# A change to a kernel

A Trainium2 kernel in raw Bass. Each change is traced through the code before it is run; then its result is given, and at the end why.

## The inputs

From the reference program:

~~~python
D_MODEL = 1024
BATCH = 1
SEQ = 256
DEPTH = 1
MIX_WIDTH = D_MODEL
POOL_WIDTH = MIX_WIDTH // 2
POOL_WINDOWS = (2, 4, 8, 16)
N_POOL_GROUPS = len(POOL_WINDOWS)
POOL_GROUP_DIM = POOL_WIDTH // N_POOL_GROUPS
ATTN_WIDTH = MIX_WIDTH - POOL_WIDTH
HEAD_DIM = 64
N_ATTN_HEADS = ATTN_WIDTH // HEAD_DIM
DILATED_BRANCHES = ((128, 1), (512, 4), (2048, 16))
ATTN_BLOCK = 128
IN_WIDTH = POOL_WIDTH + 3 * ATTN_WIDTH
N_REL_BUCKETS = 32
REL_MAX_EXACT = N_REL_BUCKETS // 2
REL_MAX_DISTANCE = 2048
N_EXPERTS = 32
TOP_K = 4
D_EXPERT = D_MODEL
SWIGLU_LIMIT = 7.0
SWIGLU_ALPHA = 1.702
MOE_BLOCK = 128
PLE_DIM = 256
NORM_EPS = 1e-6
NEG_INF = -1e30
DEPTH_2 = 2
N_A_LAYERS = DEPTH_2 // 2
N_B_LAYERS = DEPTH_2 - N_A_LAYERS
LRU_WIDTH = D_MODEL
LRU_HEADS = 8
LRU_BLOCK = LRU_WIDTH // LRU_HEADS
CONV_WIDTH = 4
LRU_C = 8.0
ATTN_HEADS = 16
ATTN_HEAD_DIM = 64
ATTN_WIDTH_2 = ATTN_HEADS * ATTN_HEAD_DIM
Q_BLOCK = 128
PEER_HEADS = 8
PEER_NKEYS = 128
PEER_TOPK = 16
PEER_QDIM = 256
def setup_inputs(seed=0):
    out = dict(first_inputs(seed))
    for name, value in second_inputs(seed + 1).items():
        if name != "x":
            out[name + "_2"] = value
    return out
def setup_inputs(seed=0):
    import zlib
    import numpy as np
    out = dict(_drawn_inputs(seed))
    spreads = {}
    factors = {'b_gate_up': 8.0,
     'b_down': 8.0,
     'g_ple': 6.614,
     'norm_mix_2': 5.139,
     'a_b_r_2': 8.0,
     'a_b_i_2': 8.0,
     'kv_norm_2': 14.609,
     'norm_ffn_2': 35.966,
     'norm_ple_2': 64.0,
     'final_norm_2': 8.045}
    for name, (base, spread) in spreads.items():
        noise = np.random.default_rng([zlib.crc32(name.encode()), seed]).standard_normal(out[name].shape)
        drawn = base * np.exp(spread * noise) if base else spread * noise
        out[name] = __import__('jax').numpy.asarray(drawn.astype(out[name].dtype))
    for name, factor in factors.items():
        out[name] = (out[name] * factor).astype(out[name].dtype)
    return out
~~~

## The kernel

This version passes the check below. Parts that the changes do not touch are left out, as marked.

~~~python
from contextlib import ExitStack
import numpy as np
import concourse.bass as bass
import concourse.mybir as mybir
F32 = mybir.dt.float32
F32R = mybir.dt.float32r
BF16 = mybir.dt.bfloat16
I32 = mybir.dt.int32
U32 = mybir.dt.uint32
ACT = mybir.ActivationFunctionType
ALU = mybir.AluOpType
AX_X = mybir.AxisListType.X
P = 128
T = 256
D = 1024
DT = D // P
TT = T // P
W = DT * T
# ... lines 19 to 38 left out
ROWS = 10
ROW = 2 * D
# ... lines 41 to 48 left out
BIG = 16 * ROW
# ... lines 50 to 56 left out
ASK, ASK_COPY, SCORE, SCORE_KEEP = (45, 49), (49, 53), (49, 53), (50, 54)
TOKENS, CHOOSE = 54, 51
TAIL_TICKS = 9
# ... lines 60 to 66 stand in the diff
C_INV = 6 * P
C_COLS = C_INV + 4 * PAD
PARAMS = {}
# ... lines 70 to 87 left out
    hot = (bucket(np.maximum(dist, 0))[None, :] == np.arange(32)[:, None]).astype(np.float32)
    return base, np.ascontiguousarray(np.broadcast_to(mask, (P, SPAN))), hot
def plan():
# ... lines 91 to 97 stand in the diff
            ("ask0_", 8), ("keys0_", 1), ("ask1_", 8), ("keys1_", 1))),
    ):
        first[name] = n
        n += chunks
# ... lines 102 to 108 stand in the diff
    return now
def by_tanh(f, t):
    return 1 <= f <= TT and t // SHARES in TANH_UNITS
class Tally:
    def __init__(self, eng, sem):
        self.eng, self.sem, self.n, self.turns = eng, sem, 0, 0
    def mark(self, ins):
        ins.then_inc(self.sem, 1)
        self.n += 1
        return self.n
    def wait(self, n=None):
        self.eng.wait_ge(self.sem, self.turns + (self.n if n is None else n))
    def link(self, ins):
        self.mark(ins)
        self.wait()
    def enter(self, turn, per, begin=0):
# ... lines 125 to 128 left out
def program(nc, io, out):
    first = plan()
    with ExitStack() as ctx:
        def sb(name, shape, dt=F32):
            return ctx.enter_context(nc.sbuf_tensor(name, shape, dt))
        def sem(name):
            return ctx.enter_context(nc.semaphore(name))
        big = sb("big", [P, BIG])
        ring = sb("ring", [P, RING, SLOT])
        xT = sb("xT", [P, W])
        hT = sb("hT", [P, W])
        mT = sb("mT", [P, W])
# ... lines 141 to 146 left out
        ps = ctx.enter_context(nc.psum_tensor("ps", [P, 8, BANK], F32))
# ... lines 148 to 155 left out
        def tile(buf, c, n=T):
            return buf[:, c * n:(c + 1) * n]
        def half(bank, e):
            return ps[:, bank + e // 2, (e % 2) * T:(e % 2 + 1) * T]
        w_loaded = [sem(f"w_loaded{k}") for k in range(RING)]
        w_used = sem("w_used")
        x_loaded = [sem(f"x_loaded{k}") for k in range(4)]
        con_loaded, par_loaded = sem("con_loaded"), sem("par_loaded")
        attn_loaded, bias_loaded = sem("attn_loaded"), sem("bias_loaded")
        x_ready, h_ready = sem("x_ready"), sem("h_ready")
        sq_ready, ss_done, rms_ready = sem("sq_ready"), sem("ss_done"), sem("rms_ready")
        eps_ready, p_loaded = sem("eps_ready"), sem("p_loaded")
        dve_step, act_step = sem("dve_step"), sem("act_step")
        names = (
# ... lines 170 to 174 left out
            "gate_ready conv_ready yg_ready lam_in lam_exp ri_ready lru_exp lru_e lru_sqrt gated_ready "
            "pq_ready scores_kept tok_ready idx_ready cv_ready cv_exp dots_ready gelu_ready coef_ready "
            "diags_ready rows_used x_turned x_kept xk_ready rms_kept hs_ready h_turned hd_act hd_dve gate_kept "
            "k_copied k_turned k2_ready v2_ready q_copied q_turned q2_ready "
            "z_done ln_ready spm_ready rc_done arg_ready w_exp a_ready o_done o_ready tile_done scored sq_tile ss_tile rt_tile gates_done sums_in sq_summed root_turned col_ready early_used late_used "
            "out_ready out_stored moe_step gu_used dn_used"
        ).split()
        S = {n: sem(n) for n in names}
# ... lines 183 to 188 stand in the diff
        TAIL = MOE_CHUNKS * MOE_COLS
        tail = big[:, TAIL:BIG]
        q1, k1, v1 = (tail[:, k * 1024:(k + 1) * 1024] for k in range(3))
# ... lines 192 to 199 left out
        prob = [hT[:, k * SPAN:(k + 1) * SPAN] for k in range(2)]
        probT = [hT[:, (2 + k) * SPAN:(3 + k) * SPAN] for k in range(2)]
# ... lines 202 to 215 left out
        m_x = tail[:, 0:MW]
        m_h2 = tail[:, 1024:1024 + MW]
        m_gu = tail[:, 2048:3072]
# ... lines 219 to 225 stand in the diff
        sq_sums = small[:, 2048:2048 + T]
        w_ri = big[:, (ROWS - 1) * ROW:ROWS * ROW]
        CHAIN = ROWS * ROW
        at = lambda a, n: big[:, CHAIN + a:CHAIN + a + n]
        k2, v2, q2 = at(0, 2 * D), at(2 * D, 2 * D), at(4 * D, D)
        scr, gatebuf = at(5 * D, D), at(6 * D, D)
        a_buf, sp_buf, w_buf, spm_buf = at(7 * D, D), at(8 * D, D), at(9 * D, D), at(10 * D, 4 * P)
        pq2 = at(7 * D, 2 * D)
        early = [at(k * D, D) for k in (0, 1, 2, 3, 4, 7, 8, 9, 10, 11)]
        late = early
# ... lines 236 to 244 stand in the diff
        def narrow(bank, c):
# ... lines 246 to 254 stand in the diff
            return buf.rearrange("p (c t) -> p c t", c=DT)[:, 4 * b:4 * b + 4, tt * P:(tt + 1) * P]
        sv, si, sif = small[:, 0:32], small[:, 32:64].bitcast(U32), small[:, 64:96]
        cand, cand2, p_tmp = small[:, 96:352], small[:, 352:608], small[:, 608:736]
# ... lines 258 to 265 left out
        def rows(n):
            return big[:, n % ROWS * ROW:(n % ROWS + 1) * ROW]
# ... lines 268 to 289 left out
        def _(sync):
# ... lines 291 to 293 left out
            def load(n, src, cols=SLOT, rows=P):
                free(n)
                sync.dma_start(ring[0:rows, n % RING, 0:cols], src).then_inc(w_loaded[n % RING], 16)
            def dense(seg, w, halves=1):
                for h in range(halves):
                    for c in range(DT):
                        load(first[seg] + h * DT + c, w[c * P:(c + 1) * P, h * SLOT:(h + 1) * SLOT])
# ... lines 301 to 303 left out
            def gate_up(e, n=None):
                for k in range(0, GU_CHUNKS, 2):
                    if n is not None:
                        sync.wait_ge(S["gu_used"], n * GU_CHUNKS + (k + 2 - GU_CHUNKS))
                    sync.dma_start(moe_pair(k), io["w_gate_up"][e, k // 2, :, :]).then_inc(moe_loaded[k // 2], 16)
# ... lines 309 to 314 left out
            def last_down(n):
                for k in range(0, DN_CHUNKS, 2):
                    sync.wait_ge(S["gu_used"], n * GU_CHUNKS + (k + 2))
                    sync.dma_start(moe_pair(k), io["w_down"][EXPERTS - 1, k // 2, :, :]).then_inc(moe_loaded[k // 2], 16)
# ... lines 319 to 329 left out
            def x_part(k):
                sync.dma_start(tile(xT, k, 512), io["x"][:, k * 512:(k + 1) * 512]).then_inc(x_loaded[k], 16)
# ... lines 332 to 335 left out
            sync.dma_start(par[:, :], io["params"]).then_inc(par_loaded, 16)
# ... lines 337 to 341 left out
            sync.dma_start(con[:, :], io["consts"]).then_inc(con_loaded, 16)
            w_in(2)
            sync.dma_start(cmask, io["reach"]).then_inc(attn_loaded, 16)
            sync.dma_start(hot, io["hot"]).then_inc(attn_loaded, 16)
            sync.dma_start(relb, io["rel_bias"]).then_inc(attn_loaded, 16)
            for n in range(3, DT):
                w_in(n)
            sync.dma_start(moe_bias, io["b_gate_up"]).then_inc(bias_loaded, 16)
            sync.dma_start(r_bias, io["b_router"].partition_broadcast(P)).then_inc(bias_loaded, 16)
# ... lines 351 to 356 left out
            load(first["w_router"], io["w_router"], DT * EXPERTS)
            load(first["b_down"], io["b_down"], rows=EXPERTS)
            sync.dma_start(pT[:, :], io["p0"]).then_inc(p_loaded, 16)
            for c in range(2):
                load(first["proj0"] + c, io["w_ple_proj"][c * P:(c + 1) * P, :])
# ... lines 362 to 368 left out
                    expert_weights(level)
            first_gate(range(PLE_EARLY, DT))
# ... lines 371 to 380 stand in the diff
                c, z = k % DT, k // DT
                sync.dma_start(early[k], io["w_kv"][c * P:(c + 1) * P, z * SLOT:(z + 1) * SLOT]).then_inc(early_loaded, 16)
            dense("wqa", io["peer_w_q"][0], 2)
            def ple_chain(q):
                if q == 0:
                    sync.wait_ge(w_used, first["proj0"] + 2)
                    sync.dma_start(pT[:, :], io["p2"][0]).then_inc(p_loaded, 16)
                for c in range(2):
                    load(first[f"proj_{q}"] + c, io["ple_w_proj"][0][c * P:(c + 1) * P, :])
                dense(f"ple_{q}", io["ple_w_gate"][0])
            w, keys = io["peer_w_q"][1], io["sub_keys"][1]
# ... lines 392 to 404 left out
            sync.dma_start(pT[:, :], io["p2"][1]).then_inc(p_loaded, 16)
# ... lines 406 to 410 left out
            sync.dma_start(hd2, io["final_row"].partition_broadcast(P)).then_inc(bias_loaded, 16)
# ... lines 412 to 418 left out
        def _(pe):
# ... lines 420 to 428 left out
            def dense(n, src, bank, ready=None, at=0, between=None, cs=range(DT)):
                for c in cs:
                    if ready is not None:
                        pe.wait_ge(ready, at + c + 1)
                    w = chunk(n + c - cs[0])
                    for e in range(DT):
                        last = pe.matmul(half(bank, e), w[:, e * P:(e + 1) * P], src(c),
                                         start=(c == 0 and e % 2 == 0), stop=(c == DT - 1), skip_group_check=True)
                    last.then_inc(w_used, 1)
                    if between:
                        between(c)
            hsrc = lambda c: tile(hT, c)
            msrc = lambda c: tile(mT, c)
# ... lines 442 to 450 left out
            for c in range(DT):
                pe.wait_ge(h_ready, c + 1)
# ... lines 453 to 460 left out
            def scores(h):
                lo = 64 * (h % 2)
                q, k = tile(q1, h // 2), tile(k1, h // 2)
                if h == 0:
                    pe.wait_ge(S["qk_ready"], 2)
                    pe.wait_ge(S["u_copied"], 6)
                if h >= 2:
                    pe.wait_ge(S["prob_ready"], h - 1)
                pe.matmul(ps[:, 4 + h % 2, 0:P], q[lo:lo + DH, 0:P], k[lo:lo + DH, 0:P], start=True, stop=True)
                pe.matmul(ps[:, 4 + h % 2, P:SPAN], q[lo:lo + DH, P:T], k[lo:lo + DH, 0:T], start=True, stop=True)\
                    .then_inc(S["score_done"], 1)
# ... lines 472 to 692 left out
            def one_tile(seg, src, tt, bank, cs=range(DT), ready=None, at=0, between=()):
                for c in cs:
                    if ready is not None:
                        pe.wait_ge(ready, at + c + 1)
                    w = chunk(first[seg] + c)
                    for e in range(DT):
                        last = pe.matmul(ps[:, bank + e // 4, (e % 4) * P:(e % 4 + 1) * P], w[:, e * P:(e + 1) * P],
                                         src(c)[:, tt * P:(tt + 1) * P], start=(c == 0 and e % 4 == 0),
                                         stop=(c == DT - 1), skip_group_check=True)
                    if tt:
                        last.then_inc(w_used, 1)
                    elif c == DT - 1:
                        last.then_inc(S["tile_done"], 1)
                    for after, piece in between:
                        if c == after:
                            piece()
            def tile_sums(j):
                tt = j % TT
                pe.wait_ge(S["sq_summed"], j - FINAL + 1)
                pe.matmul(ps[:, sums_bank[j], 0:P], ones, sq_sums[:, tt * P:(tt + 1) * P], start=True, stop=True)\
                    .then_inc(S["ss_tile"], 1)
# ... lines 714 to 720 left out
            def gate_inputs(k, tt):
# ... lines 722 to 724 left out
                last.then_inc(S["gates_done"], 1)
            def plain_sums(j):
                tt = j % TT
                pe.wait_ge(S["sq_tile"], 2 * j + 2)
                pe.wait_ge(x_ready, 8)
# ... lines 730 to 740 left out
            one_tile("ple0", hsrc, 1, 6, ready=h_ready, at=2 * DT, between=[(3, lru_sums)])
            one_tile("a_x", hsrc, 0, 4, ready=h_ready, at=3 * DT, between=[(3, lambda: weighted_sums(LRU + 1))])
            one_tile("a_x", hsrc, 1, 6, ready=h_ready, at=4 * DT,
                     between=[(2, lambda: tile_sums(FINAL)), (3, lambda: tile_sums(FINAL + 1))])
# ... lines 745 to 751 left out
                for k in range(2):
                    pe.wait_ge(S["ri_ready"], (k + 1) * DT)
                    gate_inputs(k, 1)
# ... lines 755 to 763 stand in the diff
                blocks = lambda c: slice(c * P, (c + 1) * P)
                def ple_chunk(k):
                    if q < TT:
# ... lines 767 to 770 left out
                def stationary(seg, src, bank, cs):
                    for c in cs:
                        w = ple_chunk(2 + c) if seg == "ple_" else chunk(first[f"{seg}{q}"] + c)
                        for z in range(2):
                            last = pe.matmul(ps[:, bank + z, :], src[:, blocks(c)], w[:, z * BANK:(z + 1) * BANK],
                                             start=(c == 0), stop=(c == DT - 1), skip_group_check=True)
                        last.then_inc(ple_used if seg == "ple_" else w_used, 1)
                def key_value(z, src, bank, cs):
                    for c in cs:
# ... lines 780 to 796 left out
                def turn(i, bank):
                    pe.wait_ge(S["hs_ready"], turn_no(q, i) + 1)
                    turned(scr, bank).then_inc(S["h_turned"], 1)
# ... lines 800 to 812 left out
                if q == LAST:
                    if t == TURN:
                        pe.wait_ge(S["xk_ready"], update(q, 0) + 1)
                        turned(xk[:, tt * D:(tt + 1) * D], A).then_inc(S["h_turned"], 1)
# ... lines 817 to 848 left out
                if t == KEY_TURN:
                    pe.wait_ge(S["k_copied"], 2 * q + 2)
                    turned(scr, B).then_inc(S["k_turned"], 1)
# ... lines 852 to 855 left out
                if t == QUERY_TURN:
                    pe.wait_ge(S["q_copied"], 2 * q + 2)
                    pe.wait_ge(S["v2_ready"], 2 * q + 2)
                    turned(scr, A).then_inc(S["q_turned"], 1)
                for g in range(GROUPS):
# ... lines 861 to 874 left out
                    if t == HEADS + GROUP * g + SUMS:
# ... lines 876 to 878 left out
                        for b in range(2):
                            z = ps[:, bank + b, 0:2 * n * P].rearrange("p (i j t) -> p i j t", i=2, j=n)
                            two_heads = slice(2 * b, 2 * b + 2)
                            last = pe.matmul(z[:, :, tt, :], ntri, spm[:, two_heads, :], start=False, stop=True,
                                             skip_group_check=True)
                            if tt:
                                pe.matmul(z[:, :, 0, :], ntri, sp_all[:, two_heads, 0, :], start=False, stop=True,
                                          skip_group_check=True)
                                last = pe.matmul(z[:, :, 0, :], nones, spm[:, two_heads, :], start=False, stop=True,
                                                 skip_group_check=True)
# ... lines 889 to 904 left out
                for z in range(2):
                    if two(ASK[z]):
                        if t == ASK[0]:
                            gained(2, 4, 4)
                        if t == ASK[1]:
                            pe.wait_ge(S["pq_ready"], 8 + 4 * q + 2)
# ... lines 911 to 917 left out
                if t == SCORE[1]:
                    pe.wait_ge(S["pq_ready"], 8 + 4 * q + 4)
# ... lines 920 to 929 left out
            def scores(z, tt):
                pe.wait_ge(S["pq_ready"], 4 * z + 2 * tt + 2)
                for hp in range(8):
                    last = pe.matmul(ps[:, score_bank(z, tt) + hp // 4, (hp % 4) * P:(hp % 4 + 1) * P],
                                     asked(z, tt)[:, hp * P:(hp + 1) * P], keys0[z][:, hp * P:(hp + 1) * P],
                                     start=True, stop=True)
                last.then_inc(S["scored"], 1)
# ... lines 937 to 949 left out
            def picks(f, t):
                for k in range(f * PHASE + t * SHARE, f * PHASE + (t + 1) * SHARE):
                    pe.wait_ge(S["diags_ready"], k + 1)
                    for z in range(2):
                        last = pe.matmul(ps[:, out_bank(f) + z, :], diagonal(k),
                                         rows(k)[:, D + z * BANK:D + (z + 1) * BANK],
                                         start=(k % PHASE == 0), stop=((k + 1) % PHASE == 0), skip_group_check=True)
                    last.then_inc(S["rows_used"], 1)
            def first_queries(g, cs):
                for c in cs:
# ... lines 960 to 991 stand in the diff
                    if t == begin and tt == 1:
                        pe.wait_ge(S["idx_ready"], PH // 2)
                    if begin <= t < begin + DT:
                        one_tile("wqb", hsrc, tt, ask_bank(1, tt), cs=[t - begin])
                    if t == begin + DT + 1:
                        scores(1, tt)
# ... lines 998 to 1014 left out
        def _(act):
            step = Tally(act, act_step)
            def squares(k):
                for j in range(4):
                    if k:
                        act.wait_ge(x_ready, 4 * (k - 1) + j + 1)
                    else:
                        act.wait_ge(x_loaded[j], 16)
                    act.activation(tile(mT, j, 512), tile(xT, j, 512), ACT.Square).then_inc(sq_ready, 1)
# ... lines 1024 to 1029 left out
            for b in range(2):
                act.copy(tile(k1, b, 512), ps[:, 4 + b, :]).then_inc(S["qk_ready"], 1)
            def exps(h):
                act.wait_ge(S["biased"], h + 1)
                n = stat1[:, 6 * (h % 8):6 * (h % 8) + 6]
                p = prob[h % 2]
                act.activation(p[:, 0:P], p[:, 0:P], ACT.Exp, bias=n[:, 0:1], accum_out=n[:, 2:3])
                act.activation(p[:, P:SPAN], p[:, P:SPAN], ACT.Exp, bias=n[:, 1:2], accum_out=n[:, 3:4])\
                    .then_inc(S["prob_exp"], 1)
            def copy_pt(h):
# ... lines 1040 to 1042 left out
                act.copy(probT[h % 2], ps[:, 6, 0:SPAN]).then_inc(S["pt_ready"], 1)
# ... lines 1044 to 1049 left out
            for g in range(4):
                act.activation(tile(mT, g), half(0, g), ACT.Copy, scale=col("pool_scale", g)).then_inc(S["mix_ready"], 1)
# ... lines 1052 to 1059 left out
            for j in range(4):
                act.wait_ge(x_ready, j + 1)
                act.activation(tile(mT, j, 512), tile(xT, j, 512), ACT.Square).then_inc(sq_ready, 1)
            act.wait_ge(ss_done, 2)
            act.activation(rs[:, 0:T], ps[:, 7, 0:T], ACT.Sqrt, scale=1.0 / D, bias=eps[:, 0:1]).then_inc(rms_ready, 1)
# ... lines 1065 to 1074 left out
            def expert_pass(level):
                base = EXPERTS * level
                def gathered(n):
                    act.wait_ge(S["gathered"], n + 1)
                    act.copy(m_x, ps[:, G_X, :]).then_inc(S["xg_ready"], 1)
                def outputs(n):
# ... lines 1081 to 1083 left out
                    act.copy(m_y, ps[:, G_Y, :]).then_inc(S["ytok_ready"], 1)
                def gates_out(n):
# ... lines 1086 to 1088 left out
                    act.copy(m_gateT, ps[:, G_Y, 0:T]).then_inc(S["gates_copied"], 1)
# ... lines 1090 to 1094 left out
                def gate_up_out(n):
# ... lines 1096 to 1098 left out
                    act.copy(tile(m_gu, 0, BANK), ps[:, G_GU, :]).then_inc(S["gu_copied_act"], 1)
# ... lines 1100 to 1129 left out
            def tile_squares(buf, tt, at):
                for b in range(2):
                    act.wait_ge(x_ready, at + 2 * tt + b + 1)
                    act.activation(of_tile(buf, b, tt), of_tile(xT, b, tt), ACT.Square).then_inc(S["sq_tile"], 1)
            def tile_root(j):
                tt = j % TT
                bias = eps[:, 1:2] if LRU <= j < FINAL else eps[:, 0:1]
                act.wait_ge(S["ss_tile"], j + 1)
                act.activation(rs[:, tt * P:(tt + 1) * P], ps[:, sums_bank[j], 0:P], ACT.Sqrt, scale=1.0 / D, bias=bias)\
                    .then_inc(S["rt_tile"], 1)
            def tile_gates(tt):
                if tt:
                    used_through(act, "ple0", 8)
                else:
                    act.wait_ge(S["tile_done"], 1)
# ... lines 1145 to 1154 left out
            for tt in range(TT):
                tile_gates(tt)
                tile_squares(mT, tt, 8)
                tile_root(LRU + tt)
            tile_root(FINAL)
            tile_root(FINAL + 1)
            for tt in range(TT):
                for k, name in enumerate(("b_r", "b_i")):
                    act.wait_ge(S["gates_done"], 2 * tt + k + 1)
                    for h in range(DT):
                        act.activation(tile(lru[2 + k], h)[:, tt * P:(tt + 1) * P], narrow(2 * k, h), ACT.Sigmoid,
# ... lines 1166 to 1168 left out
            for h in range(DT):
                act.activation(tile(lru[4], h), tile(lru[2], h), ACT.Exp, scale=sp[:, 72 + h:73 + h])
                act.activation(tile(lru[5], h), tile(lru[2], h), ACT.Tanh, scale=sp[:, 80 + h:81 + h])\
# ... lines 1172 to 1178 stand in the diff
                else:
                    act.wait_ge(S["tile_done"], 3)
                for b in range(2):
                    act.activation(of_tile(lru[1], b, tt), ps[:, 4 + 2 * tt + b, :].rearrange("p (c t) -> p c t", c=4),
                                   ACT.Gelu_apprx_tanh).then_inc(S["yg_ready"], 1)
            def chain(q, t):
                tt, A, B = q % TT, pair_a(q), pair_b(q)
                n = tt + 1
                x = xk[:, tt * D:(tt + 1) * D]
# ... lines 1188 to 1190 left out
                def square(i):
                    m = update(q, i)
                    act.wait_ge(S["xk_ready"], m + 1)
                    step.link(act.activation(scr, x, ACT.Square, accum_out=ss[:, m:m + 1]))
# ... lines 1195 to 1230 left out
                if t == KEY_COPY:
# ... lines 1232 to 1235 left out
                    for z in range(2):
                        act.copy(halves(scr, z), ps[:, B + z, :]).then_inc(S["k_copied"], 1)
                if t == KEY_KEEP:
                    act.wait_ge(S["k_turned"], q + 1)
                    for z in range(2):
                        act.copy(halves(k2[:, tt * D:(tt + 1) * D], z), ps[:, B + z, :]).then_inc(S["k2_ready"], 1)
# ... lines 1242 to 1246 left out
                if t == QUERY_KEEP:
                    act.wait_ge(S["q_turned"], q + 1)
                    for z in range(2):
                        act.copy(halves(q2, z), ps[:, A + z, :]).then_inc(S["q2_ready"], 1)
                for g in reversed(range(GROUPS)):
# ... lines 1252 to 1266 left out
                    if t == HEADS + GROUP * g + KEEP:
                        act.wait_ge(S["o_done"], no + 1)
                        act.copy(gatebuf[:, 2 * g * P:2 * (g + 1) * P], ps[:, bank, 0:2 * P]).then_inc(S["o_ready"], 1)
# ... lines 1270 to 1273 left out
                for z in range(2):
                    if t == ASK_COPY[z]:
                        used_through(act, f"ask{z}_{q}", 8)
                        for b in range(2):
                            act.copy(halves(pq2[:, z * D:(z + 1) * D], b), ps[:, A + b, :]).then_inc(S["pq_ready"], 1)
                    if t == SCORE_KEEP[z]:
                        used_through(act, f"keys{z}_{q}", 1)
                        act.wait_ge(S["idx_ready"], PH * (q + 2))
                        for b in range(2):
                            act.copy(tile(mT, 2 * z + b, BANK), ps[:, B + b, :]).then_inc(S["scores_kept"], 1)
# ... lines 1284 to 1299 stand in the diff
                act.wait_ge(S["cv_ready"], n + 1)
                u = n % UNITS
                e = cv[:, u * PTOP:(u + 1) * PTOP]
                act.activation(e, e, ACT.Exp, bias=p_nmax[:, u:u + 1], accum_out=p_sum[:, u:u + 1])\
                    .then_inc(S["cv_exp"], 1)
            def share(f, t):
# ... lines 1306 to 1308 left out
                at = slice(k % PICKS, k % PICKS + SHARE)
# ... lines 1310 to 1313 left out
                act.wait_ge(S["coef_ready"], n + 1)
                for k in range(n * SHARE, (n + 1) * SHARE):
                    if k >= DIAGS:
# ... lines 1317 to 1330 stand in the diff
                    for n, piece in chosen(f, t):
# ... lines 1332 to 1341 stand in the diff
                        act.wait_ge(S["x_turned"], tt + 1)
                        for z in range(2):
                            act.copy(xk[:, tt * D + z * BANK:tt * D + (z + 1) * BANK], ps[:, 4 + z, :])\
# ... lines 1345 to 1350 left out
        def _(dve):
            step = Tally(dve, dve_step)
            link, mark = step.link, step.mark
            def norm(k, gains, dsts=(hT,), sem_=h_ready):
# ... lines 1355 to 1360 left out
            def add_to_x(seg, chunks):
                used_through(dve, seg, chunks)
                for b in range(4):
                    dve.tensor_tensor(tile(xT, b, 512), ps[:, b, :], tile(xT, b, 512), ALU.add).then_inc(x_ready, 1)
# ... lines 1365 to 1367 left out
            for c in range(DT):
                dve.wait_ge(x_loaded[c // 2], 16)
                dve.tensor_scalar(tile(hT, c), tile(xT, c), col("g_mix", c), None, ALU.mult).then_inc(S["u_ready"], 1)
# ... lines 1371 to 1375 left out
            for c in range(DT):
                dve.tensor_tensor(tile(mT, c), tile(hT, c), rs[:, T:2 * T], ALU.mult).then_inc(h_ready, 1)
# ... lines 1378 to 1431 left out
            for c in range(DT):
                dve.wait_ge(x_ready, c // 2 + 1)
                dve.tensor_scalar(tile(hT, c), tile(xT, c), col("g_ffn", c), None, ALU.mult).then_inc(S["u_ready"], 1)
# ... lines 1435 to 1462 left out
            def routed_gates():
                for tt in range(TT):
# ... lines 1465 to 1471 left out
                    for k in range(1, TOP_K):
                        ins = dve.scalar_tensor_tensor(gm, hot_k(k), gate[:, k:k + 1], gm, op0=ALU.mult, op1=ALU.add)
# ... lines 1474 to 1565 left out
            for tt in range(TT):
                for b in range(2):
                    dve.tensor_tensor(of_tile(xT, b, tt), wide_tile(G_OUT, b, tt), of_tile(xT, b, tt), ALU.add)\
                        .then_inc(x_ready, 1)
# ... lines 1570 to 1576 stand in the diff
                tt = j % TT
                here, at = slice(tt * P, (tt + 1) * P), slice(T + tt * P, T + (tt + 1) * P)
                dve.wait_ge(S["rt_tile"], j + 1)
                link(dve.reciprocal(rs[:, at], rs[:, here]))
                for c in range(DT):
                    dst = xT if move_x else hT
                    ins = dve.scalar_tensor_tensor(tile(dst, c)[:, here], tile(xT, c)[:, here], gain(c), rs[:, at],
                                                   op0=ALU.mult, op1=ALU.mult)
                    if not move_x:
                        ins.then_inc(h_ready, 1)
                    elif c % 4 == 3:
                        ins.then_inc(x_ready, 1)
            def gated_embed(tt):
                for b in range(2):
# ... lines 1591 to 1593 left out
                    dve.tensor_tensor(of_tile(xT, b, tt), m, of_tile(xT, b, tt), ALU.add).then_inc(x_ready, 1)
# ... lines 1595 to 1625 left out
            def conv(tt):
                here = slice(tt * P, (tt + 1) * P)
                if tt:
                    used_through(dve, "a_x", 8)
                else:
                    dve.wait_ge(S["tile_done"], 2)
# ... lines 1632 to 1636 left out
                for back in range(1, CONV):
                    w = lambda c: col("conv_w", (3 - back) * DT + c)
                    for c in range(DT):
                        step.wait(marks[c])
                        if tt:
                            begin = tile(lru[0], c)[:, P:P + back]
# ... lines 1643 to 1645 left out
                        ins = dve.scalar_tensor_tensor(rest, narrow(4 + 2 * tt, c)[:, 0:P - back], w(c), rest,
                                                       op0=ALU.mult, op1=ALU.add)
                        if back < CONV - 1:
                            marks[c] = mark(ins)
# ... lines 1650 to 1659 left out
            for b in range(4):
                dve.wait_ge(S["ri_ready"], 3 * DT + 2 * b + 2)
                mark(dve.tensor_tensor(tile(lru[3], b, 512), tile(lru[3], b, 512), tile(lru[0], b, 512), ALU.mult))
# ... lines 1663 to 1697 stand in the diff
                link(dve.match_replace(tmp, vals[:, 0:8], src, -3e38))
                link(dve.max(vals[:, 8:16], tmp))
                link(dve.max_index(idx[:, 8:16], vals[:, 8:16], tmp))
# ... lines 1701 to 1707 stand in the diff
                    src = mT[:, hp * P:(hp + 1) * P]
                at = slice(half_ * PTOP, (half_ + 1) * PTOP)
                top16(sv[:, at], si[:, at], src, p_tmp)
            def best_pairs(n):
                u = n % UNITS
                vals = cv[:, u * PTOP:(u + 1) * PTOP]
                mark(dve.tensor_copy(sif, si))
# ... lines 1715 to 1736 left out
            def choose(n, piece):
                if piece < 2:
                    best_keys(n, piece)
                elif piece == 2:
                    best_pairs(n)
                else:
                    rows_of(n)
            def share(f, t):
# ... lines 1745 to 1749 left out
                for k in range(n * SHARE, (n + 1) * SHARE):
                    dve.wait_ge(rows_loaded[k % ROWS], 16 * (k // ROWS + 1))
                    r = rows(k)[:, 0:D]
                    ins = dve.scalar_tensor_tensor(r, r, 1.0, tok, op0=ALU.mult, op1=ALU.mult,
# ... lines 1754 to 1784 left out
            def chain(q, t):
# ... lines 1786 to 1791 left out
                def add(bank):
                    for z in range(2):
                        ins = dve.tensor_tensor(halves(x, z), ps[:, bank + z, :], halves(x, z), ALU.add)
# ... lines 1795 to 1800 left out
                def scale(i):
                    dve.tensor_scalar(scr, x, rms(i), None, ALU.mult).then_inc(S["hs_ready"], 1)
# ... lines 1803 to 1820 left out
                if t == GATED:
                    for z in range(2):
                        dve.wait_ge(S["gate_kept"], 2 * q + z + 1)
                        link(dve.tensor_tensor(halves(gatebuf, z), ps[:, B + z, :], halves(gatebuf, z), ALU.mult))
                        ins = dve.tensor_tensor(halves(x, z), halves(gatebuf, z), halves(x, z), ALU.add)
# ... lines 1826 to 1838 left out
                if t == VALUE_KEEP:
                    used_through(dve, f"kv{q}", 16 if q else 16 - EARLY)
                    for z in range(2):
                        dve.tensor_copy(halves(v2[:, tt * D:(tt + 1) * D], z), ps[:, A + z, :]).then_inc(S["v2_ready"], 1)
# ... lines 1843 to 1860 left out
                if t == ADD3:
                    used_through(dve, f"bo{q}", 8)
                    add(A)
                if t == SCALE3:
# ... lines 1865 to 1873 stand in the diff
                    if f:
                        chain(f - 1, t)
            for t in range(TAIL_TICKS):
                chain(3, t)
        @block.gpsimd
        def _(pool):
# ... lines 1880 to 1889 left out
                pool.dma_start(dst[:, P:SPAN], skew[:, P - 1:P - 1 + T]).then_inc(S["toep_loaded"], 16)
            for n in range(2 * UNITS):
                pool.wait_ge(S["idx_ready"], n + 1)
# ... lines 1893 to 1900 stand in the diff
                        .then_inc(rows_loaded[k % ROWS], 16)
def kernel(**inputs):
# ... lines 1903 to 1908 left out
    def by_partition(w, blocks):
        e, rows, width = w.shape
        return w.reshape(e, rows // (blocks * P), blocks, P, width).transpose(0, 1, 3, 2, 4)\
            .reshape(e, rows // (blocks * P), P, blocks * width)
# ... lines 1913 to 1951 left out
    io = {k: nc.dram_tensor(f"in_{k}", v.shape, mybir.dt.from_np(v.dtype), kind="ExternalInput").ap()
# ... lines 1953 to 1958 left out
~~~

## The check

Each version is built for the chip and then run in the instruction-level simulator with its race detector on. The run must end, and the outputs must be finite and agree with the reference within bounds. A version can fail by a data race, a semaphore race, a deadlock, NaN or inf, wrong values, a read of memory that it has not written, or a refusal by the build. The simulator fills memory that was never written with NaN and refuses most reads of bytes that still belong to an earlier tile.

## Change 1, to the kernel above

~~~diff
--- before.py
+++ after.py
@@ -60,7 +60,11 @@
 TANH_UNITS = 3, 4
 GELU_CUBE, GELU_SLOPE = 0.044715, (2.0 / np.pi) ** 0.5
 LAST, LAST_PROJ = PHASES - 1, 40
-ASK_HERE, ASK_HERE_COPY, ASK_NEXT, ASK_NEXT_COPY = 0, 8, 16, 24
+FIRST_NEXT, ASK_HERE, ASK_NEXT = 0, 11, 19
+FIRST_CHOICES = {0: (1, 2), 1: (1, 3), 2: (2, 0), 4: (2, 1), 6: (2, 2), 8: (2, 3), 10: (3, 0), 12: (3, 1), 14: (3, 2),
+                 16: (3, 3), 21: (4, 0), 22: (4, 1), 23: (4, 2), 24: (4, 3), 26: (5, 0), 28: (5, 1), 30: (5, 2),
+                 32: (5, 3), 34: (6, 0), 36: (6, 1), 38: (6, 2), 40: (6, 3), 42: (7, 0), 44: (7, 1), 45: (7, 2), 47: (7, 3)}
+QUERY_GROUPS = (range(0, 4), range(4, 8))
 EARLY = 10
 PLE_EARLY = 5
 C_IDENT, C_ONES, C_TRIU, C_NTRI, C_NONES, C_IOTA = (P * k for k in range(6))
@@ -91,7 +95,7 @@
     first, n = {}, 0
     for name, chunks in (
         ("w_in", 16), ("w_pool", 1), ("w_out", 8), ("w_router", 1), ("b_down", 1), ("proj0", 2), ("ple0", 8),
-        ("a_x", 8), ("a_y", 8), ("a_out", 8),
+        ("a_x", 8), ("a_y", 8),
         ("wqa", 8), ("wqb", 8),
         *((f"{name}{q}", chunks) for q in range(TT) for name, chunks in (
             ("proj_", 2), ("ple_", 8), ("kv", 16 - EARLY * (q == 0)), ("bq", 8), ("bo", 8),
@@ -102,7 +106,7 @@
     return first
 def chosen(f, t):
     if f == 0:
-        return [(2 + t // 8, t % 8 // 2)] if t % 2 == 0 else []
+        return [FIRST_CHOICES[t]] if t in FIRST_CHOICES else []
     now = [(PH * f + 2 + j // 4, j % 4) for j in range(24) if int(1.75 * j) == t]
     if f < PHASES - 1 and CHOOSE <= t < CHOOSE + 8:
         now.append((PH * (f + 1) + (t - CHOOSE) // 4, (t - CHOOSE) % 4))
@@ -183,6 +187,7 @@
         moe_loaded = [sem(f"moe_loaded{k}") for k in range(MOE_CHUNKS // 2)]
         keys_loaded, gates_loaded = sem("keys_loaded"), sem("gates_loaded")
         early_loaded, late_loaded = sem("early_loaded"), sem("late_loaded")
+        a_out_loaded, a_out_used = [sem(f"a_out_loaded{k}") for k in range(2)], sem("a_out_used")
         rows_loaded = [sem(f"rows_loaded{k}") for k in range(ROWS)]
         def used_through(eng, seg, chunks):
             eng.wait_ge(w_used, first[seg] + chunks)
@@ -219,7 +224,8 @@
         m_y = tail[:, 3072:3584]
         m_g, m_u, m_sig, m_h = (tail[:, 5120 + MW * k:5120 + MW * (k + 1)] for k in range(4))
         G_X, G_GU, G_Y, G_OUT = 0, 1, 3, 4
-        lru = [big[:, k * W:(k + 1) * W] for k in range(8)]
+        lru = [big[:, k * W:(k + 1) * W] for k in range(6)]
+        a_out = [big[:, 6 * ROW + c * D:6 * ROW + (c + 1) * D] for c in range(DT)]
         sp, edge = small[:, 0:96], small[:, 96:120]
         both_gains, sum_gains = small[:, 120:128], small[:, 128:136]
         sum_weights = small[:, 1024:2048]
@@ -236,9 +242,8 @@
         xk, hd, hd2 = hT, xT[:, 0:D], xT[:, D:2 * D]
         g_arg, g_rest = (small[:, 3456 + SHARE * k:3456 + SHARE * (k + 1)] for k in range(2))
         ss, rt, rr = (small[:, 3400 + 16 * k:3416 + 16 * k] for k in range(3))
-        sq5 = lru[2]
         PLE, LRU, FINAL, FFN = 0, 2, 4, 6
-        sums_bank = (7, 6, 4, 6, 0, 1, 7, 6)
+        sums_bank = (7, 6, 4, 6, 0, 1, 7, 4)
         def wide_tile(bank, b, tt):
             at = ps[:, bank + 2 * b:bank + 2 * b + 2, :].rearrange("p k (h t) -> p (k h) t", h=2)
             return at[:, :, tt * P:(tt + 1) * P]
@@ -246,9 +251,9 @@
             return ps[:, bank + c // 4, (c % 4) * P:(c % 4 + 1) * P]
         keys0 = (scr, gatebuf)
         def asked(z, tt):
-            return scr if z else big[:, (ROWS - 2) * ROW + tt * D:(ROWS - 2) * ROW + (tt + 1) * D]
+            return scr if z else (big[:, 5 * ROW:5 * ROW + D], mT[:, D:2 * D])[tt]
         def ask_bank(z, tt):
-            return ((4, 2), (4, 0))[z][tt]
+            return ((4, 4), (4, 0))[z][tt]
         def score_bank(z, tt):
             return ((0, 4), (4, 0))[z][tt]
         def of_tile(buf, b, tt):
@@ -371,10 +376,15 @@
             sync.wait_ge(x_ready, 8)
             for k, gate in enumerate(("w_r", "w_i")):
                 sync.dma_start(w_ri[:, k * D:(k + 1) * D], io[gate]).then_inc(gates_loaded, 16)
+            def out_weights(part, cs):
+                for c in cs:
+                    sync.dma_start(a_out[c], io["a_w_out"][c * P:(c + 1) * P, :]).then_inc(a_out_loaded[part], 16)
+            out_weights(0, range(0, 6))
             dense("a_x", io["a_w_in"])
             for c in range(DT):
                 load(first["a_y"] + c, io["a_w_in"][c * P:(c + 1) * P, SLOT:2 * SLOT])
-            dense("a_out", io["a_w_out"])
+            sync.wait_ge(S["gates_done"], 4)
+            out_weights(1, range(6, DT))
             for z in range(2):
                 sync.dma_start(keys0[z], io["sub_keys"][0][:, z * SLOT:(z + 1) * SLOT]).then_inc(keys_loaded, 16)
             for k in range(EARLY):
@@ -755,9 +765,23 @@
             one_tile("a_y", hsrc, 0, 4, between=[(4, second_gates)])
             one_tile("a_y", hsrc, 1, 6)
             pe.wait_ge(S["ri_ready"], 3 * DT)
-            one_tile("a_out", msrc, 0, 0, ready=S["gated_ready"])
+            def out_tile(tt, cs):
+                for c in cs:
+                    pe.wait_ge(S["gated_ready"], tt * DT + c + 1)
+                    pe.wait_ge(a_out_loaded[c // 6], (96, 32)[c // 6])
+                    for e in range(DT):
+                        last = pe.matmul(ps[:, 2 * tt + e // 4, (e % 4) * P:(e % 4 + 1) * P], a_out[c][:, e * P:(e + 1) * P],
+                                         tile(mT, c)[:, tt * P:(tt + 1) * P], start=(c == 0 and e % 4 == 0),
+                                         stop=(c == DT - 1), skip_group_check=True)
+                    if tt:
+                        last.then_inc(a_out_used, 1)
+                    elif c == DT - 1:
+                        last.then_inc(S["tile_done"], 1)
+            out_tile(0, range(DT))
             pe.wait_ge(S["ri_ready"], 4 * DT)
-            one_tile("a_out", msrc, 1, 2, ready=S["gated_ready"], at=DT, between=[(2, lambda: tile_sums(FFN))])
+            out_tile(1, range(0, 3))
+            tile_sums(FFN)
+            out_tile(1, range(3, 4))
             def chain(q, t):
                 tt, A, B = q % TT, pair_a(q), pair_b(q)
                 n = tt + 1
@@ -960,32 +984,37 @@
                     if g == 0:
                         pe.wait_ge(h_ready, 5 * DT + c + 1)
                     w = chunk(first["wqa"] + c)
-                    for e in range(4):
-                        last = pe.matmul(ps[:, ask_bank(0, 0) + g, e * P:(e + 1) * P],
-                                         w[:, (4 * g + e) * P:(4 * g + e + 1) * P], tile(hT, c)[:, 0:P],
-                                         start=(c == 0 and e == 0), stop=(c == DT - 1), skip_group_check=True)
+                    for e in QUERY_GROUPS[g]:
+                        last = pe.matmul(ps[:, ask_bank(0, 0) + e // 4, (e % 4) * P:(e % 4 + 1) * P],
+                                         w[:, e * P:(e + 1) * P], tile(hT, c)[:, 0:P],
+                                         start=(c == 0 and e % 4 == 0), stop=(c == DT - 1), skip_group_check=True)
                 if cs[-1] == DT - 1:
                     last.then_inc(S["tile_done"], 1)
             def first_scores(g):
                 pe.wait_ge(S["pq_ready"], g + 1)
-                for hp in range(4 * g, 4 * g + 4):
-                    last = pe.matmul(ps[:, score_bank(0, 0) + g, (hp % 4) * P:(hp % 4 + 1) * P],
+                for hp in QUERY_GROUPS[g]:
+                    last = pe.matmul(ps[:, score_bank(0, 0) + hp // 4, (hp % 4) * P:(hp % 4 + 1) * P],
                                      asked(0, 0)[:, hp * P:(hp + 1) * P], keys0[0][:, hp * P:(hp + 1) * P],
                                      start=True, stop=True)
                 last.then_inc(S["scored"], 1)
             first_queries(0, range(DT))
-            tile_sums(FFN + 1)
             pe.wait_ge(keys_loaded, 32)
             first_queries(1, range(0, 2))
             first_scores(0)
             first_queries(1, range(2, DT))
-            pe.wait_ge(h_ready, 7 * DT)
-            one_tile("wqa", hsrc, 1, ask_bank(0, 1), cs=range(0, 2))
+            out_tile(1, range(4, 5))
             first_scores(1)
+            out_tile(1, range(5, DT))
             tokens(0)
-            one_tile("wqa", hsrc, 1, ask_bank(0, 1), cs=range(2, DT))
-            scores(0, 1)
+            pe.wait_ge(x_ready, 20)
+            tile_sums(FFN + 1)
             for t in range(TICKS):
+                if t == FIRST_NEXT:
+                    pe.wait_ge(h_ready, 7 * DT)
+                if FIRST_NEXT <= t < FIRST_NEXT + DT:
+                    one_tile("wqa", hsrc, 1, ask_bank(0, 1), cs=[t - FIRST_NEXT])
+                if t == FIRST_NEXT + DT + 1:
+                    scores(0, 1)
                 for tt, begin in ((0, ASK_HERE), (1, ASK_NEXT)):
                     if t == begin and tt == 0:
                         pe.wait_ge(S["scores_kept"], 2)
@@ -1172,7 +1201,7 @@
                     .then_inc(S["lru_exp"], 1)
             for b in range(4):
                 act.wait_ge(S["lru_e"], b + 1)
-                act.activation(tile(lru[6], b, 512), tile(lru[5], b, 512), ACT.Sqrt).then_inc(S["lru_sqrt"], 1)
+                act.activation(tile(lru[2], b, 512), tile(lru[5], b, 512), ACT.Sqrt).then_inc(S["lru_sqrt"], 1)
             for tt in range(TT):
                 if tt:
                     used_through(act, "a_y", 8)
@@ -1284,16 +1313,20 @@
             def queries(z, tt):
                 if tt:
                     used_through(act, ("wqa", "wqb")[z], DT)
-                elif z:
+                else:
                     act.wait_ge(S["tile_done"], 7)
                 if z:
                     act.wait_ge(S["scored"], 3 + tt)
                 for b in range(2):
-                    if z == tt == 0:
-                        act.wait_ge(S["tile_done"], 5 + b)
                     act.copy(tile(asked(z, tt), b, BANK), ps[:, ask_bank(z, tt) + b, :]).then_inc(S["pq_ready"], 1)
+            def first_queries():
+                for g, es in enumerate(QUERY_GROUPS):
+                    act.wait_ge(S["tile_done"], 5 + g)
+                    at = slice(es[0] * P, (es[-1] + 1) * P)
+                    src = ps[:, ask_bank(0, 0) + es[0] // 4, es[0] % 4 * P:(es[-1] % 4 + 1) * P]
+                    act.copy(asked(0, 0)[:, at], src).then_inc(S["pq_ready"], 1)
             def keep(z):
-                act.wait_ge(S["scored"], 1 + 2 * z + 2)
+                act.wait_ge(S["scored"], 3 + 2 * z)
                 for b in range(2):
                     act.copy(tile(mT, 2 * z + b, BANK), ps[:, score_bank(z, 1) + b, :]).then_inc(S["scores_kept"], 1)
             def exps(n):
@@ -1317,14 +1350,12 @@
                         act.wait_ge(S["rows_used"], k + 1 - DIAGS)
                     act.activation(diagonal(k), ident, ACT.Copy, scale=coef[:, k % PICKS:k % PICKS + 1])\
                         .then_inc(S["diags_ready"], 1)
-            for tt in range(TT):
-                tile_squares(sq5, tt, 16)
-                tile_root(FFN + tt)
-            queries(0, 0)
+            tile_squares(mT, 0, 16)
+            tile_root(FFN)
+            first_queries()
             exps(0)
-            exps(1)
-            queries(0, 1)
-            keep(0)
+            tile_squares(mT, 1, 16)
+            tile_root(FFN + 1)
             for f in range(PHASES):
                 for t in range(TICKS):
                     share(f, t)
@@ -1332,10 +1363,14 @@
                         if piece == 3:
                             exps(n)
                     if f == 0:
-                        for tt, at in ((0, ASK_HERE_COPY), (1, ASK_NEXT_COPY)):
-                            if t == at:
+                        if t == FIRST_NEXT + DT:
+                            queries(0, 1)
+                        if t == FIRST_NEXT + DT + 2:
+                            keep(0)
+                        for tt, begin in ((0, ASK_HERE), (1, ASK_NEXT)):
+                            if t == begin + DT:
                                 queries(1, tt)
-                        if t == ASK_NEXT_COPY + 2:
+                        if t == ASK_NEXT + DT + 2:
                             keep(1)
                     if f == 0 and t in (6 * SHARES + 1, 7 * SHARES + 1):
                         tt = t // SHARES - 6
@@ -1570,7 +1605,7 @@
             def sum_blocks(j):
                 tt = j % TT
                 dve.wait_ge(S["sq_tile"], 2 * (j if j < FINAL else j - 2) + 2)
-                blocks = (sq5 if j >= FFN else mT).rearrange("p (c t) -> p t c", c=DT)
+                blocks = mT.rearrange("p (c t) -> p t c", c=DT)
                 dve.tensor_reduce(sq_sums[:, tt * P:(tt + 1) * P], blocks[:, tt * P:(tt + 1) * P, :], AX_X, ALU.add)\
                     .then_inc(S["sq_summed"], 1)
             def tile_norm(j, gain, move_x=False):
@@ -1663,35 +1698,38 @@
             for b in range(4):
                 dve.wait_ge(S["lru_exp"], 2 * b + 2)
                 a, th = tile(lru[4], b, 512), tile(lru[5], b, 512)
-                link(dve.tensor_tensor(tile(lru[6], b, 512), a, a, ALU.mult))
-                dve.scalar_tensor_tensor(th, tile(lru[6], b, 512), 1.0, th, op0=ALU.add, op1=ALU.mult)\
+                link(dve.tensor_tensor(tile(lru[2], b, 512), a, a, ALU.mult))
+                dve.scalar_tensor_tensor(th, tile(lru[2], b, 512), 1.0, th, op0=ALU.add, op1=ALU.mult)\
                     .then_inc(S["lru_e"], 1)
             def gated(c, tt):
                 here = slice(tt * P, (tt + 1) * P)
                 dve.wait_ge(S["yg_ready"], 2 * tt + c // 4 + 1)
-                dve.tensor_tensor(tile(mT, c)[:, here], tile(lru[7], c)[:, here], tile(lru[1], c)[:, here], ALU.mult)\
+                dve.tensor_tensor(tile(mT, c)[:, here], tile(lru[0], c)[:, here], tile(lru[1], c)[:, here], ALU.mult)\
                     .then_inc(S["gated_ready"], 1)
             for b in range(4):
                 dve.wait_ge(S["lru_sqrt"], b + 1)
-                link(dve.tensor_tensor(tile(lru[3], b, 512), tile(lru[3], b, 512), tile(lru[6], b, 512), ALU.mult))
+                link(dve.tensor_tensor(tile(lru[3], b, 512), tile(lru[3], b, 512), tile(lru[2], b, 512), ALU.mult))
                 for c in (2 * b, 2 * b + 1):
-                    mark(dve.tensor_tensor_scan(tile(lru[7], c), tile(lru[4], c), tile(lru[3], c), 0.0,
+                    mark(dve.tensor_tensor_scan(tile(lru[0], c), tile(lru[4], c), tile(lru[3], c), 0.0,
                                                 ALU.mult, ALU.add))
                 step.wait()
                 for c in (2 * b, 2 * b + 1):
                     gated(c, 0)
             for c in range(DT):
                 gated(c, 1)
-            for tt in range(TT):
+            def add_recurrent(tt):
                 if tt:
-                    used_through(dve, "a_out", 8)
+                    dve.wait_ge(a_out_used, DT)
                 else:
                     dve.wait_ge(S["tile_done"], 4)
                 for b in range(2):
                     dve.tensor_tensor(of_tile(xT, b, tt), ps[:, 2 * tt + b, :].rearrange("p (c t) -> p c t", c=4),
                                       of_tile(xT, b, tt), ALU.add).then_inc(x_ready, 1)
                 sum_blocks(FFN + tt)
+            def ffn_norm(tt):
                 tile_norm(FFN + tt, lambda c: col("norm_ffn", c))
+            add_recurrent(0)
+            ffn_norm(0)
             def top16(vals, idx, src, tmp):
                 link(dve.max(vals[:, 0:8], src))
                 mark(dve.max_index(idx[:, 0:8], vals[:, 0:8], src))
@@ -1701,7 +1739,7 @@
             def best_keys(n, half_):
                 f, hp = n // PH, 2 * (n % PH) + half_
                 if f == 0:
-                    dve.wait_ge(S["scored"], hp // 4 + 1 if hp < 8 else 4)
+                    dve.wait_ge(S["scored"], 4 if hp >= DT else [hp in es for es in QUERY_GROUPS].index(True) + 1)
                     src = ps[:, score_bank(hp // 8, 0) + hp % 8 // 4, (hp % 4) * P:(hp % 4 + 1) * P]
                 else:
                     dve.wait_ge(S["scores_kept"], 4 * (f - 1) + 2 * (hp // 8) + 2)
@@ -1865,9 +1903,12 @@
                     scale(2)
                 if t == GAIN3:
                     gain(2, B, (hd, "norm_ffn", DT))
-            for n in range(2):
-                for piece in range(4):
-                    choose(n, piece)
+            for piece in range(4):
+                choose(0, piece)
+            for piece in range(2):
+                choose(1, piece)
+            add_recurrent(1)
+            ffn_norm(1)
             for f in range(PHASES):
                 for t in range(TICKS):
                     share(f, t)
@@ -1893,8 +1934,10 @@
                 for k in range(n * PTOP, (n + 1) * PTOP):
                     if k >= ROWS:
                         pool.wait_ge(S["rows_used"], k + 1 - ROWS)
-                    elif k == ROWS - 2:
-                        pool.wait_ge(S["scored"], 3)
+                    elif k == 5:
+                        pool.wait_ge(S["scored"], 2)
+                    elif k == 6:
+                        pool.wait_ge(a_out_used, DT)
                     at = k % PICKS
                     pool.indirect_dma_start(out=rows(k), out_offset=None, in_=io[f"uv{n // UNITS}"],
                                             in_offset=bass.IndirectOffsetOnAxis(ap=rows_at[:, at:at + 1], axis=0))\
~~~

### Trace

1. Hunks in diff order:
- Constants: new tick numbers, `FIRST_CHOICES`, `QUERY_GROUPS`.
- `plan`: `a_out` leaves the ring. `chosen`: a table serves f=0.
- New semaphores `a_out_loaded[2]`, `a_out_used`.
- `lru` shrinks to 6 rows of `big`; `a_out` takes rows 6-9.
- `sq5` is removed; `sums_bank[7]` goes 6→4.
- `asked(0,·)` becomes row 5 and the upper half of `mT`; `ask_bank(0,1)` goes 2→4.
- Sync: `out_weights`, with a `gates_done` wait.
- PE: `out_tile`, split around first queries and scores; wqa tile 1 moves into the ticks.
- ACT: sqrt into `lru[2]`; `first_queries`; squares into `mT`; `exps(1)` moves to the loop.
- DVE: lru renames; the scan writes `lru[0]`; `add_recurrent`/`ffn_norm` split; tile 1 follows part of `choose`.
- Pool: row waits at k=5 and k=6.

2. Addresses. ROW = 2048 = W, so `lru[0..5]` are rows 0-5. `a_out[c]` starts at 12288 + 1024c: c=0..5 fill rows 6-8, and c=6,7 fill row 9, which is `w_ri`. Does the second load overwrite gate weights in use? `sync.wait_ge(S["gates_done"], 4)` precedes it, and the fourth increment sits on the last of four `gate_inputs`. The first load follows `x_ready` ≥ 8, reached when the MoE result has been added to x, so the expert matmuls are finished. Any left-out buffer in rows 6-8 during the embedding stage is not printed; nothing printed reads there.

3. Load counts. Part 0 is six DMAs, 6·16 = 96; part 1 is 2·16 = 32. The wait is `(96, 32)[c // 6]` on `a_out_loaded[c // 6]`: c=0 and 5 wait for 96, c=6 for 32. Each is the full total, which the Trainium skill's DMA page says is the only value meaning all data landed. Closed.

4. Does sync hang at `gates_done`? All a_x and a_y loads are issued before it, and `second_gates` runs after a_y chunk 4 of tile 0. PE needs no later load to get there. The wqa loads follow, and `first[...]` offsets shift together with the removed eight uses, since `out_tile` increments `a_out_used` rather than `w_used`.

5. `lru[2]` reuse. DVE writes a·a into block b after `lru_exp` ≥ 2b+2, when ACT's Exp and Tanh on h=2b, 2b+1 have read it; the ACT queue is strict FIFO. The `scalar_tensor_tensor` reads it and raises `lru_e`; ACT's Sqrt then overwrites after `lru_e` ≥ b+1; DVE multiplies after `lru_sqrt` ≥ b+1. Each turn is ordered.

6. The scan writes `lru[0]`, the conv output. Remaining readers: DVE's `lru[3]*lru[0]`, marked, and covered because later `link` calls wait for the whole tally; and PE's gate matmuls. The multiply waits `ri_ready` up to 3·8+6+2 = 32, so every sigmoid, hence every gate matmul, is done before the first scan. Gated reads follow `step.wait()`.

7. `mT` now holds squares. ACT writes tile 0 after `x_ready` 17 and 18, which DVE raises after `tile_done` 4, after `out_tile(0)`. Tile 1 squares need `x_ready` 19 and 20, after `a_out_used` 8. `out_tile(1)` meanwhile reads only columns of tile 1. `sum_blocks(6)` waits `sq_tile` 2·4+2 = 10, `sum_blocks(7)` 12; four tiles of two came earlier. Counts agree.

8. Does `asked(0,1)` = `mT[:,1024:2048]` clobber squares unread? `queries(0,1)` waits for wqa uses, which follow PE's `h_ready` 56, which follows `ffn_norm(1)` and its sum. `keep(0)` writes the lower half after scored 3; `keep(1)` the upper half after scored 5, when `scores(0,1)` (number 3) has read it. No overlap in time.

9. Banks. `out_tile(0)` uses 0-1 after `ri_ready` 24, `out_tile(1)` 2-3 after 32. First queries use 4 and 5; group copies wait `tile_done` 5 and 6. `first_scores(0)` fills bank 0, `(1)` bank 1; unit 0 and 1 keys (hp 0-3) read bank 0 with scored 1, unit 2 waits scored 2. `tile_sums(7)` writes bank 4 after `first_scores(1)` waited `pq_ready` 2, so both ACT copies are finished. wqa tile 1 overwrites bank 4 only after `h_ready` 56, behind ACT's root. `tokens` and `out_bank` bodies are left out; old code held wqa partials in 2-3 across `tokens(0)`, so that call cannot use those banks.

10. Tick pipeline. wqa tile 1 at t=0..7; ACT copies at 8 (`pq_ready` 4); PE scores at 9; `keep(0)` at 10; PE at 11 waits `scores_kept` 2 before reusing 4-5. wqb tile 0 t=11..18, `tile_done` 7, copy at 19 with scored 3, scores at 20 (scored 4), DVE unit 4 at t=21. At t=19 PE waits `idx_ready` 4, given by (3,3) at DVE t=16, before writing banks 0-1. wqb tile 1 ends at 26, copy 27 (`pq_ready` 8), scores 28, `keep(1)` 29 with scored 5. Each consumer follows its producer by a tick, so no cycle shows.

11. Choice order: unit 2 ends at t=8, unit 3 at 16, unit 4 at 24, unit 5 at 32, unit 6 at 40, unit 7 at 47. All 28 − 2 pieces left after the prologue's six appear? Unit 1 has two and units 2-7 have 24: 26 entries, correct. `exps(1)` comes at t=1 with (1,3), after `cv_ready` from t=0.

12. Pre-loop cycle check. DVE: tile 0 add, norm, `choose(0)`, two pieces of unit 1, then `a_out_used` 8. PE reaches that through first queries and `first_scores(1)`, needing ACT copies, the loads and the norm of tile 0. ACT's `exps(0)` needs DVE piece 2, which needs scored 1. Then ACT squares tile 1 and PE sums it. Runs through.

13. Pool. Rows 0-4 follow `idx_ready` 1, after all gated reads. k=5 waits scored 2, after both reads of `asked(0,0)` in row 5. k=6 waits `a_out_used` 8, which also protects 7-9 in queue order. Row 5's former sqrt input was read by ACT before it wrote queries there.

14. DVE's earlier `choose` now precedes `sq_sums` (small 2048-2303). Printed scratch ends at 736; other scratch placements are left out.

15. No fault follows from printed lines. The riskiest new access is the gather into rows 5-9 over queries and output weights; `pool.wait_ge(S["scored"], 2)` and `pool.wait_ge(a_out_used, DT)` close it. Residual doubt lies in left-out scratch and bank maps. The forecast is a pass.

Verdict before the run: it passes the check (chance of passing: 77 in 100).

### Result

The version deadlocked.

~~~text
DeadlockException: Deadlock detected!
simulate(): machine quiescent with 25 timeline(s) still parked — deadlock:
  Core 0: DVE waits for PL, PL waits for DVE.
  The program has branches, so an instruction said to be still to come may never run.
  Core 0: DVE is stuck at I-12017 (TensorScalarPtr, kernel.py:1791): rows_loaded8 (Sem251) is 192 and must be >= 208. PL I-15434 (DMACopy, kernel.py:1942) would add 16, but comes 2 instructions after I-15431, where PL is stuck; 38 more instructions would add to it.
  Core 0: PL is stuck at I-15431 (EventSemaphore, just 
~~~

## Trying a fix

DVE waits at I-12017 for `rows_loaded8` to reach 208 and it stands at 192. By `16 * (k // ROWS + 1)` with ROWS 10, that is pick k = 128, the first of unit 8. The cut message hides PL's semaphore. It is likely `idx_ready` at 9, since Pool waits for n + 1. Phase 1's own list starts at `PH * f + 2`, unit 10, so phase 0 must choose units 8 and 9. The old `(2 + t // 8, t % 8 // 2)` did, at even ticks 48 to 62; `FIRST_CHOICES` stops at (7, 3). Step 11 counted only to unit 7. A repair must supply eight pieces, in unit order, before phase 1 needs them. The table, which DVE and ACT share through `chosen`, is the place; their old ticks are free.

~~~diff
--- before.py
+++ after.py
@@ -64,5 +64,6 @@
 FIRST_CHOICES = {0: (1, 2), 1: (1, 3), 2: (2, 0), 4: (2, 1), 6: (2, 2), 8: (2, 3), 10: (3, 0), 12: (3, 1), 14: (3, 2),
                  16: (3, 3), 21: (4, 0), 22: (4, 1), 23: (4, 2), 24: (4, 3), 26: (5, 0), 28: (5, 1), 30: (5, 2),
-                 32: (5, 3), 34: (6, 0), 36: (6, 1), 38: (6, 2), 40: (6, 3), 42: (7, 0), 44: (7, 1), 45: (7, 2), 47: (7, 3)}
+                 32: (5, 3), 34: (6, 0), 36: (6, 1), 38: (6, 2), 40: (6, 3), 42: (7, 0), 44: (7, 1), 45: (7, 2), 47: (7, 3),
+                 48: (8, 0), 50: (8, 1), 52: (8, 2), 54: (8, 3), 56: (9, 0), 58: (9, 1), 60: (9, 2), 62: (9, 3)}
 QUERY_GROUPS = (range(0, 4), range(4, 8))
 EARLY = 10
~~~

Units 8 and 9 again raise `idx_ready` to 9 and 10 before phase 1 starts, so Pool can gather pick 128. Their keys read the lower half of `mT`, which `keep(0)` filled at tick 10, and ACT's `exps` follow from the same table. These ticks served the passing kernel. The remaining risk is a wrong value or race in phases 1 to 3 that the deadlock hid, or left-out scratch; phase 0 had already run without a report. Chance of passing: 87 in 100.

The patched version passed the check.

The pass confirms that units 8 and 9 were the missing work and that their eight pieces fit at even ticks 48 to 62; the patched version was not run on a chip. The patch cures the fault, adds no wait and gives up no part of the change. Another place to mend is `chosen`, whose early return for f = 0 skips the branch at `CHOOSE`; no run tested that.

## Why change 1 failed

The rule is in the code: `pool.wait_ge(S["idx_ready"], n + 1)` holds the gathers of unit n until n + 1 units have been counted. Without units 8 and 9 the count stays at 8 when phase 0 ends, and DVE waits for pick 128, which belongs to unit 8, before it can choose unit 10. Pool waits for DVE's count and DVE waits for Pool's gather. Before the change the formula in `chosen` covered units 2 to 9, after the prologue's units 0 and 1. A chip would hang too (not run): the Trainium skill's page on debugging hangs lists unsatisfiable semaphore waits as a cause.

The trace in hindsight. Step 11 held the deciding count and got it wrong: "All 28 − 2 pieces left after the prologue's six appear?" The 28 covers only units 1 to 7, so the table was measured against its own extent. Nothing checked where f = 1 resumes.

The prologue and phase 0 together must deliver units 0 to 9. That makes 40 pieces; less the prologue's six, 34 are required against 26 entries. The patched version has all 34.

Step 15's "No fault follows from printed lines" and its forecast of a pass fail with it. Step 10's "no cycle shows" holds only for the query and score pipeline that it traces, and step 12's "Runs through" only for the part before the tick loop. Step 13 examined Pool's new row waits but not its `idx_ready` wait past n = 7.

To carry over. When a schedule formula is replaced by a table, list every item the old formula produced, including work done ahead for the next phase, and check that the table ends where the next phase's own schedule begins.
